# Start-up of the first input projection: order of the x transposes, the weight split in two parts, and the sample columns

A Trainium2 kernel in Tile, reviewed for correctness before it was run.

## The reference

~~~python
import math
import jax, jax.numpy as jnp
from jax import lax
import numpy as np
D_MODEL = 2048
BATCH = 1
SEQ = 512
DEPTH = 1
DEC_BATCH = 8
DEC_SEQ = 4
PAST_LEN = 4096
PAGE_SIZE = 128
M_HEADS = 4
M_WIDTH = D_MODEL
M_HEAD_DIM = M_WIDTH // M_HEADS
M_CHUNK = 64
A_HEADS = 32
A_HEAD_DIM = 64
A_KV_HEADS = 4
A_GROUP = A_HEADS // A_KV_HEADS
A_WIDTH = A_HEADS * A_HEAD_DIM
A_KV_WIDTH = A_KV_HEADS * A_HEAD_DIM
WINDOW = 128
DN_ALPHA = (2.0 * DEPTH) ** 0.25
DN_BETA = (8.0 * DEPTH) ** -0.25
LN_EPS = 1e-5
SPLITS = (M_WIDTH, M_WIDTH, M_WIDTH, M_WIDTH, M_WIDTH,
          A_WIDTH, A_KV_WIDTH, A_KV_WIDTH, A_WIDTH,
          D_MODEL, D_MODEL,
          M_HEADS, M_HEADS)
SPLIT_SCALES = (1.0, 1.0, DN_BETA, 1.0, 1.0,
                1.0, 1.0, DN_BETA, 1.0,
                1.0, 1.0,
                1.0, 1.0)
IN_COLS = sum(SPLITS)
kernel_name = 'hybrid_mlstm_swa_decode_step'
def _layernorm(x, w, b):
    xf = x.astype(jnp.float32)
    mu = jnp.mean(xf, axis=-1, keepdims=True)
    var = jnp.mean(jnp.square(xf - mu), axis=-1, keepdims=True)
    return (xf - mu) * lax.rsqrt(var + LN_EPS) * w.astype(jnp.float32) + b.astype(jnp.float32)
def _alibi_slopes():
    return 2.0 ** (-8.0 * jnp.arange(1, A_HEADS + 1, dtype=jnp.float32) / A_HEADS)
def _in_proj(x, w_in, b_igate, b_fgate):
    B, T, _ = x.shape
    u = jnp.einsum('btd,dc->btc', x, w_in)
    parts = []
    start = 0
    for width in SPLITS:
        parts.append(u[..., start:start + width])
        start += width
    q_m, k_m, v_m, o_m, z_m, q_a, k_a, v_a, z_a, g_m, g_a, i_pre, f_pre = parts
    mh = lambda a: a.reshape(B, T, M_HEADS, M_HEAD_DIM)
    ig = (i_pre + b_igate).astype(jnp.float32)
    lf = jax.nn.log_sigmoid((f_pre + b_fgate).astype(jnp.float32))
    return (mh(q_m), mh(k_m), mh(v_m), o_m, z_m,
            q_a.reshape(B, T, A_KV_HEADS, A_GROUP, A_HEAD_DIM),
            k_a.reshape(B, T, A_KV_HEADS, A_HEAD_DIM),
            v_a.reshape(B, T, A_KV_HEADS, A_HEAD_DIM),
            z_a, g_m, g_a, ig, lf)
def _mlstm_chunk(carry, inp):
    C, n, m = carry
    q, k, v, ig, lf = inp
    L = q.shape[2]
    b = jnp.cumsum(lf, axis=-1)
    causal = jnp.tril(jnp.ones((L, L), dtype=bool))
    log_d = jnp.where(causal, b[..., :, None] - b[..., None, :] + ig[..., None, :], -jnp.inf)
    log_inter = b + m[..., None]
    m_row = jnp.maximum(jnp.max(log_d, axis=-1), log_inter)
    d = jnp.exp(log_d - m_row[..., None])
    inter = jnp.exp(log_inter - m_row)
    s = jnp.einsum('bhtd,bhsd->bhts', q, k) * d
    num = jnp.einsum('bhts,bhsd->bhtd', s, v) + inter[..., None] * jnp.einsum('bhtk,bhkv->bhtv', q, C)
    den = jnp.sum(s, axis=-1) + inter * jnp.einsum('bhtk,bhk->bht', q, n)
    h = num / jnp.maximum(jnp.abs(den), jnp.exp(-m_row))[..., None]
    b_last = b[..., -1]
    log_w = b_last[..., None] - b + ig
    m_new = jnp.maximum(b_last + m, jnp.max(log_w, axis=-1))
    w = jnp.exp(log_w - m_new[..., None])
    decay = jnp.exp(b_last + m - m_new)
    C_new = decay[..., None, None] * C + jnp.einsum('bhsk,bhsv->bhkv', w[..., None] * k, v)
    n_new = decay[..., None] * n + jnp.einsum('bhs,bhsk->bhk', w, k)
    return (C_new, n_new, m_new), h
def _mlstm(q, k, v, ig, lf, C0, n0, m0):
    B, T = q.shape[:2]
    L = math.gcd(M_CHUNK, T)
    nc = T // L
    def to_chunks(a):
        a = a.astype(jnp.float32).reshape((B, nc, L) + a.shape[2:])
        return jnp.moveaxis(jnp.moveaxis(a, 1, 0), 3, 2)
    qc = to_chunks(q) * (M_HEAD_DIM ** -0.5)
    carry0 = (C0.astype(jnp.float32), n0.astype(jnp.float32), m0.astype(jnp.float32))
    (C, n, m), h = lax.scan(_mlstm_chunk, carry0,
                            (qc, to_chunks(k), to_chunks(v), to_chunks(ig), to_chunks(lf)))
    h = jnp.swapaxes(jnp.moveaxis(h, 0, 1), 2, 3).reshape(B, T, M_HEADS, M_HEAD_DIM)
    return h, C, n, m
def _sink_attend(q, k, v, dist, valid, slopes, sinks):
    s = jnp.einsum('...qhgd,...khd->...hgqk', q, k).astype(jnp.float32) * (A_HEAD_DIM ** -0.5)
    s = s - slopes.reshape(A_KV_HEADS, A_GROUP)[:, :, None, None] * dist[..., None, None, :, :].astype(jnp.float32)
    s = jnp.where(valid[..., None, None, :, :], s, -jnp.inf)
    sink = jnp.broadcast_to(sinks.astype(jnp.float32).reshape(A_KV_HEADS, A_GROUP)[:, :, None, None],
                            s.shape[:-1] + (1,))
    p = jax.nn.softmax(jnp.concatenate([s, sink], axis=-1), axis=-1)[..., :-1]
    return jnp.einsum('...hgqk,...khd->...qhgd', p.astype(v.dtype), v)
def _swa_prompt(q, k, v, slopes, sinks):
    B, S = q.shape[:2]
    nb = S // WINDOW
    qb = q.reshape(B, nb, WINDOW, A_KV_HEADS, A_GROUP, A_HEAD_DIM)
    kb = k.reshape(B, nb, WINDOW, A_KV_HEADS, A_HEAD_DIM)
    vb = v.reshape(B, nb, WINDOW, A_KV_HEADS, A_HEAD_DIM)
    pad = ((0, 0), (1, 0), (0, 0), (0, 0), (0, 0))
    kk = jnp.concatenate([jnp.pad(kb, pad)[:, :-1], kb], axis=2)
    vv = jnp.concatenate([jnp.pad(vb, pad)[:, :-1], vb], axis=2)
    qi = jnp.arange(WINDOW)[:, None]
    kj = jnp.arange(2 * WINDOW)[None, :]
    dist = qi + WINDOW - kj
    blk = jnp.arange(nb)[:, None, None]
    valid = (dist >= 0) & (dist < WINDOW) & ((blk > 0) | (kj >= WINDOW))
    out = _sink_attend(qb, kk, vv, dist, valid, slopes, sinks)
    return out.reshape(B, S, A_WIDTH)
def _swa_sample(q, k_new, v_new, k_buf, v_buf, slopes, sinks):
    B, T = q.shape[:2]
    Wb = k_buf.shape[1]
    k_all = jnp.concatenate([k_buf.astype(k_new.dtype), k_new], axis=1)
    v_all = jnp.concatenate([v_buf.astype(v_new.dtype), v_new], axis=1)
    qi = jnp.arange(T)[:, None]
    kj = jnp.arange(Wb + T)[None, :]
    dist = Wb + qi - kj
    valid = (dist >= 0) & (dist < WINDOW)
    out = _sink_attend(q, k_all, v_all, dist, valid, slopes, sinks)
    return out.reshape(B, T, A_WIDTH), k_all[:, T:], v_all[:, T:]
def _merge(x, h_m, o_m, z_m, h_a, z_a, g_m, g_a, mlstm_norm_w, w_proj_m, w_proj_a, w_out, ln_w, ln_b):
    B, T, _ = x.shape
    mu = jnp.mean(h_m, axis=-1, keepdims=True)
    var = jnp.mean(jnp.square(h_m - mu), axis=-1, keepdims=True)
    hn = (h_m - mu) * lax.rsqrt(var + LN_EPS) * mlstm_norm_w.astype(jnp.float32).reshape(M_HEADS, M_HEAD_DIM)
    br_m = hn.reshape(B, T, M_WIDTH) * jax.nn.sigmoid(o_m) * jax.nn.silu(z_m)
    br_a = h_a * jax.nn.silu(z_a)
    y = (jax.nn.sigmoid(g_m) * jnp.einsum('btc,cd->btd', br_m, w_proj_m)
         + jax.nn.sigmoid(g_a) * jnp.einsum('btc,cd->btd', br_a, w_proj_a))
    out = jnp.einsum('btc,cd->btd', y, w_out)
    return _layernorm(DN_ALPHA * x + out, ln_w, ln_b).astype(x.dtype)
def setup_inputs(seed: int = 0) -> dict:
    key = jax.random.key(seed)
    ks = jax.random.split(key, 18)
    f32 = jnp.float32
    wb = min(WINDOW, PAST_LEN)
    col_scale = jnp.concatenate([jnp.full((w,), s, f32) for w, s in zip(SPLITS, SPLIT_SCALES)])
    return {
        'x_prompt': jax.random.normal(ks[0], (BATCH, SEQ, D_MODEL), f32),
        'x_sample': jax.random.normal(ks[1], (DEC_BATCH, DEC_SEQ, D_MODEL), f32),
        'state_mlstm_C': jax.random.normal(ks[2], (DEC_BATCH, M_HEADS, M_HEAD_DIM, M_HEAD_DIM), f32),
        'state_mlstm_n': jax.random.normal(ks[3], (DEC_BATCH, M_HEADS, M_HEAD_DIM), f32),
        'state_mlstm_m': 0.5 * jax.random.normal(ks[4], (DEC_BATCH, M_HEADS), f32),
        'state_attn_k': jax.random.normal(ks[5], (DEC_BATCH, wb, A_KV_HEADS, A_HEAD_DIM), f32),
        'state_attn_v': 0.6 * jax.random.normal(ks[6], (DEC_BATCH, wb, A_KV_HEADS, A_HEAD_DIM), f32),
        'w_in': jax.random.normal(ks[7], (D_MODEL, IN_COLS), f32) * (D_MODEL ** -0.5) * col_scale,
        'b_igate': 0.1 * jax.random.normal(ks[8], (M_HEADS,), f32),
        'b_fgate': jnp.linspace(3.0, 6.0, M_HEADS, dtype=f32) + 0.1 * jax.random.normal(ks[9], (M_HEADS,), f32),
        'mlstm_norm_w': 1.0 + 0.1 * jax.random.normal(ks[10], (M_WIDTH,), f32),
        'attn_sinks': 0.5 * jax.random.normal(ks[11], (A_HEADS,), f32),
        'w_proj_m': jax.random.normal(ks[12], (M_WIDTH, D_MODEL), f32) * (M_WIDTH ** -0.5) * DN_BETA,
        'w_proj_a': jax.random.normal(ks[13], (A_WIDTH, D_MODEL), f32) * (A_WIDTH ** -0.5) * DN_BETA,
        'w_out': jax.random.normal(ks[14], (D_MODEL, D_MODEL), f32) * (D_MODEL ** -0.5) * DN_BETA,
        'ln_w': 1.0 + 0.1 * jax.random.normal(ks[15], (D_MODEL,), f32),
        'ln_b': 0.1 * jax.random.normal(ks[16], (D_MODEL,), f32),
    }
def reference(x_prompt, x_sample, state_mlstm_C, state_mlstm_n, state_mlstm_m, state_attn_k, state_attn_v,
              w_in, b_igate, b_fgate, mlstm_norm_w, attn_sinks, w_proj_m, w_proj_a, w_out, ln_w, ln_b):
    slopes = _alibi_slopes()
    y_p = x_prompt
    for _ in range(DEPTH):
        (q_m, k_m, v_m, o_m, z_m, q_a, k_a, v_a, z_a, g_m, g_a, ig, lf) = _in_proj(y_p, w_in, b_igate, b_fgate)
        Bp, Sp = y_p.shape[:2]
        C0 = jnp.zeros((Bp, M_HEADS, M_HEAD_DIM, M_HEAD_DIM), jnp.float32)
        n0 = jnp.zeros((Bp, M_HEADS, M_HEAD_DIM), jnp.float32)
        m0 = jnp.zeros((Bp, M_HEADS), jnp.float32)
        h_m, C_p, n_p, m_p = _mlstm(q_m, k_m, v_m, ig, lf, C0, n0, m0)
        h_a = _swa_prompt(q_a, k_a, v_a, slopes, attn_sinks)
        buf = min(WINDOW, Sp)
        k_buf_p = k_a[:, Sp - buf:]
        v_buf_p = v_a[:, Sp - buf:]
        y_p = _merge(y_p, h_m, o_m, z_m, h_a, z_a, g_m, g_a, mlstm_norm_w, w_proj_m, w_proj_a, w_out, ln_w, ln_b)
    y_s = x_sample
    for _ in range(DEPTH):
        (q_m, k_m, v_m, o_m, z_m, q_a, k_a, v_a, z_a, g_m, g_a, ig, lf) = _in_proj(y_s, w_in, b_igate, b_fgate)
        h_m, C_s, n_s, m_s = _mlstm(q_m, k_m, v_m, ig, lf, state_mlstm_C, state_mlstm_n, state_mlstm_m)
        h_a, k_buf_s, v_buf_s = _swa_sample(q_a, k_a, v_a, state_attn_k, state_attn_v, slopes, attn_sinks)
        y_s = _merge(y_s, h_m, o_m, z_m, h_a, z_a, g_m, g_a, mlstm_norm_w, w_proj_m, w_proj_a, w_out, ln_w, ln_b)
    return (y_p, y_s, C_p, n_p, m_p, k_buf_p, v_buf_p, C_s, n_s, m_s, k_buf_s, v_buf_s)
_drawn_inputs = setup_inputs
def setup_inputs(seed=0):
    import zlib
    import numpy as np
    out = dict(_drawn_inputs(seed))
    spreads = {}
    factors = {'mlstm_norm_w': 8.0, 'attn_sinks': 8.0, 'w_proj_a': 3.275}
    for name, (base, spread) in spreads.items():
        noise = np.random.default_rng([zlib.crc32(name.encode()), seed]).standard_normal(out[name].shape)
        drawn = base * np.exp(spread * noise) if base else spread * noise
        out[name] = __import__('jax').numpy.asarray(drawn.astype(out[name].dtype))
    for name, factor in factors.items():
        out[name] = (out[name] * factor).astype(out[name].dtype)
    return out
~~~

## The kernel before

This version passed the check below.

Parts that the change does not touch are left out, as marked.

~~~python
from contextlib import ExitStack
import numpy as np
import concourse.bass as bass
from concourse import mybir
F32 = mybir.dt.float32
F32R = mybir.dt.float32r
AF = mybir.ActivationFunctionType
ALU = mybir.AluOpType
D = 2048
SEQ = 512
NB = 8
NTS = 4
NS = NB * NTS
T = SEQ + NS
KT = D // 128
MH = 4
MD = 512
AH = 32
KVH = 4
GRP = 8
HD = 64
QM, KM, VM, OM, ZM, QA, KA, VA_, ZA, GM, GA, GI = (
    0, 2048, 4096, 6144, 8192, 10240, 12288, 12544, 12800, 14848, 16896, 18944)
ALPHA = float(np.float32(2.0 ** 0.25))
EPS = 1e-5
NEG = -1.0e30
MSCALE = float(np.float32(MD ** -0.5))
SLOPES = [float(np.float32(2.0 ** (-8.0 * (h + 1) / AH))) for h in range(AH)]
# ... lines 29 to 50 left out
def build(tc, nc, i, o, dbg=None):
    es = ExitStack()
    with es:
        _build(tc, nc, i, o, es)
def _build(tc, nc, i, o, es):
    PSUM = bass.MemoryType.PSUM
    ALL = slice(0, 128)
    def pool(stack, name, bufs, space=None, side=None):
# ... lines 59 to 62 left out
        return stack.enter_context(tc.tile_pool(name=name, bufs=bufs, **kw))
    y_p, y_s, C_p, n_p, m_p, kb_p, vb_p, C_s, n_s, m_s, kb_s, vb_s = o
    V, A, G, PE = nc.vector, nc.scalar, nc.gpsimd, nc.tensor
    cst = pool(es, "cst", 1, side="left")
    act = pool(es, "act", 8, side="left")
    wr = pool(es, "wr", 3)
    wp = pool(es, "wp", 2)
    evp = pool(es, "ev", 3)
    psB = pool(es, "psB", 4, PSUM)
# ... lines 72 to 77 left out
    def sm():
        return psB.tile([128, 512], F32, tag="sm", name=nm("sm"))
    def ev(n=T):
        return evp.tile([128, n], F32, tag="ev", name=nm("ev"))
    def r32(ap):
        return ap.bitcast(F32)
    def two(ap):
# ... lines 85 to 91 left out
    def tick():
        with ExitStack() as place:
            if state.get("end"):
                place.enter_context(tc.issue_after(state["end"].ins))
# ... lines 96 to 101 left out
    cc = cst.tile([128, C_DIST], F32, name="cc")
    sel = cst.tile([128, 32], F32R, name="sel")
    row_h = cst.tile([68, 4], F32R, name="row_h")
    nc.sync.dma_start(cc[:, C_ID:C_ID + 128], i["consts"][:, C_ID:C_ID + 128])
    ident = cc[:, C_ID:C_ID + 128]
    wn = cst.tile([128, 16], F32, name="wn")
    bi = cst.tile([4, 2], F32, name="bi")
    m0t = cst.tile([4, NB], F32, name="m0t")
    m0 = m0t[:]
    sinkb = cst.tile([128, AH], F32, name="sinkb")
    nsinkb = cst.tile([128, AH], F32, name="nsinkb")
    sinkc = cst.tile([128, 1], F32, name="sinkc")
    mh = cst.tile([128, 8], F32, name="mh")
    ones_r = cst.tile([128, 2], F32R, name="ones_r")
    colT1 = cst.tile([128, 5, 4, 4], F32, name="colT1")
    colT2 = cst.tile([128, 5, 3, 4], F32, name="colT2")
    nM = cst.tile([68, T], F32R, name="nM")
    dcb = cst.tile([128, MH, NB], F32, name="dcb")
    dcc = cst.tile([8, MH], F32, name="dcc")
    m8r = cst.tile([128, 8], F32R, name="m8r")
    d_brm = dr.tile([16, 128, T], F32, name="d_brm")
    d_bra = dr.tile([16, 128, T], F32, name="d_bra")
    d_qa = dr.tile([128, 2, GRP, NS], F32, name="d_qa")
    d_ka = dr.tile([2, 128, T], F32, name="d_ka")
    d_vr = dr.tile([T, 256], F32, name="d_vr")
    d_ks = dr.tile([NS, 256], F32, name="d_ks")
    d_q = dr.tile([16, 128, T], F32, name="d_q")
    d_k = dr.tile([16, 128, T], F32, name="d_k")
    d_v = dr.tile([16, 128, T], F32, name="d_v")
    d_g = dr.tile([16, 128, T], F32, name="d_g")
    d_sgm = dr.tile([16, 128, T], F32, name="d_sgm")
    d_sga = dr.tile([16, 128, T], F32, name="d_sga")
    d_t = dr.tile([16, 128, T], F32, name="d_t")
    d_y = dr.tile([16, 128, T], F32, name="d_y")
    d_o = dr.tile([12, 128, T], F32, name="d_o")
    d_kv = dr.tile([MH, 2, 4, 32, 512], F32, name="d_kv")
    def kview(name):
        return i[name].rearrange("(kt p) c -> p kt c", p=128)
    win = kview("w_in")
    def load_part(raw, wv, c0, half, ks_=slice(0, 8)):
        state["load"] = nc.sync.dma_start(raw[:, ks_], wv[:, half * 8 + ks_.start:half * 8 + ks_.stop, c0:c0 + 128])
    def load_half(wv, c0, half):
        raw = wr.tile([128, 8, 128], F32, tag="raw", name=nm("raw"))
        load_part(raw, wv, c0, half)
        return raw
    def split(raw, p=None, tags=("wh", "wl"), parts=1, behind=None):
        p = p or wp
        wh = p.tile([128, 8, 128], F32R, tag=tags[0], name=nm("wh"))
        wl = p.tile([128, 8, 128], F32R, tag=tags[1], name=nm("wl"))
        n = 8 // parts
        for k in range(0, 8, n):
            with tc.issue_after(behind[k // n].ins) if behind else ExitStack():
                state["cast"] = A.copy(wh[:, k:k + n], raw[:, k:k + n])
            state["split"] = V.tensor_tensor(out=wl[:, k:k + n], in0=raw[:, k:k + n], in1=r32(wh[:, k:k + n]),
                                             op=ALU.subtract)
        return wh, wl
    def products(ps, half, wh, wl, xh, xl, cols, every=8, ks=slice(0, 8)):
        for kk in range(ks.start, ks.stop):
            k = half * 8 + kk
            for n, (a, b) in enumerate(((wh, xh), (wh, xl), (wl, xh))):
                for f, c, w in cols:
                    state["product"] = PE.matmul(ps[f][:, :w], a[:, kk], b(k, c, w),
                                                 start=(k == 0 and n == 0), stop=(k == 15 and n == 2))
            if (k + 1) % every == 0:
                tick()
    EVEN = ((0, 0, 272), (1, 272, 272))
    def bank():
        return psA.tile([128, 512], F32, tag="bank", name=nm("bank"))
    def mm():
        return [bank(), bank()]
    def gemm(wv, c0, xh, xl, cols=EVEN, raws=(None, None), every=8, prio=0, before=None, ps=None, halves_=(0, 1)):
        ps = ps or mm()
        for half in halves_:
            if before:
                before(half)
            raw = raws[half] or load_half(wv, c0, half)
            with tc.high_priority(offset=prio) if prio else ExitStack():
                wh, wl = split(raw)
            products(ps, half, wh, wl, xh, xl, cols, every)
        return ps
    def halves(ps, ap, r=ALL):
        return [(ps[f][r, :HT], ap[:, f * HT:f * HT + HT]) for f in range(2)]
    def hilo(src, hi, lo, eng=None):
        state["x_cast"] = A.copy(hi, src)
        (eng or V).tensor_tensor(out=lo, in0=src, in1=r32(hi), op=ALU.subtract)
    def act_tiles(p, s):
        return [p.tile([128, 4, T], F32R, tag="act", name=nm(s)) for _ in range(4)]
    def whole(tiles):
        return lambda k, c, w: tiles[k // 4][:, k % 4, c:c + w]
    HT = T // 2
    def quad(p, s):
        return [p.tile([128, 8, HT], F32R, tag="act", name=nm(s + n)) for n in "hl"]
    a11, a21 = quad(act, "a11"), quad(act, "a21")
    xk2 = [[act.tile([128, 4, T], F32R, tag="act", name=nm("xk2")) for _ in range(2)] for _ in range(2)]
    def xview(p):
        def of(k, c, w):
            if k < 8:
                return (a11, a21)[c // HT][p][:, k, c % HT:c % HT + w]
            return xk2[p][k // 4 - 2][:, k % 4, c:c + w]
        return of
    xh, xl = xview(0), xview(1)
    esX = ExitStack()
    act2 = pool(esX, "act2", 6, side="left")
    S = {}
    esQ = ExitStack()
    wr2 = pool(esQ, "wr2", 3)
    pe_ = pool(esQ, "pe", 1)
    esG = ExitStack()
    tx = pool(esG, "tx", 1)
    esXr = ExitStack()
    xr = pool(esXr, "xr", 2)
    n2r = tx.tile([128, 8, HT], F32, name="n2r")[:]
    s1r, n3r = (act2.tile([128, 8, HT], F32, tag="act", name=nm("r"))[:] for _ in range(2))
    def two_k(ch):
        return slice(ch * 2, ch * 2 + 2)
    xs_src = i["x_sample"].rearrange("b t d -> (b t) d")
    xp_src = i["x_prompt"][0].rearrange("(t p) d -> p t d", p=128)
    warm = sm()
    for _ in range(20):
        PE.transpose(warm[:, 0:128], ident, ident)
    raw0, xt = [], []
    xs = wr2.tile([128, 8, 128], F32, tag="raw2", name=nm("xs"))
    for q in range(4):
        nc.scalar.dma_start(xs[q * 32:q * 32 + 32, 0:4].rearrange("p a b -> p (a b)"), xs_src[:, q * 512:q * 512 + 512])
    for c0, n in ((0, 256), (256, 256), (512, 512), (1024, 512), (1536, 512)):
        if c0 < 1536:
            t_ = xr.tile([128, 4, n], F32, tag=f"x{n}", name=nm("xr"))[:]
        else:
            t_ = act2.tile([128, 8, HT], F32, tag="act", name=nm("xr"))[:].rearrange("p a b -> p (a b)")
            t_ = blk(t_[:, 0:4 * n])
        xdma = nc.sync.dma_start(t_, xp_src[:, :, c0:c0 + n])
        xt += [t_[:, :, c:c + 128] for c in range(0, n, 128)]
        if c0 == 0:
            raw0.append(wr.tile([128, 8, 128], F32, tag="raw", name=nm("raw")))
            load_part(raw0[0], win, VA_, 0, slice(0, 4))
        elif c0 == 256:
            load_part(raw0[0], win, VA_, 0, slice(4, 8))
        elif c0 == 1024:
            raw0.append(load_half(win, VA_, 1))
    state["load"] = xdma
    graw = blk(xs[:, 4], 2)
    with tc.issue_after(xdma.ins):
        for half in range(2):
            nc.sync.dma_start(graw[:, half].rearrange("p (k c) -> p k c", c=8), win[:, half * 8:half * 8 + 8, GI:GI + 8])
        raw0.append(load_half(win, VA_ + 128, 0))
    gate_w = [wr2.tile([128, 8, 128], F32R, tag="raw2", name=nm("wg")) for _ in range(2)]
    for t_ in gate_w:
        G.memset(r32(t_[:]), 0.0)
    pxs = bank()
    def x_group(g, behind=None):
        for q in range(2):
            k = g * 2 + q
            pt = sm()
            for t in range(4):
                with tc.issue_after(behind.ins) if behind and q == 0 else ExitStack():
                    PE.transpose(pt[:, t * 128:t * 128 + 128], xt[k][:, t], ident)
            if k == 2:
                for c in range(4):
                    PE.transpose(pxs[:, c * 128:c * 128 + 128], xs[:, c], ident)
            if k < 8:
                hilo(pt[:, 0:HT], a11[0][:, k], a11[1][:, k])
                hilo(pt[:, HT:SEQ], a21[0][:, k, 0:SEQ - HT], a21[1][:, k, 0:SEQ - HT])
                if k in (1, 3):
                    state["k", k] = state["x_cast"]
            else:
                hilo(pt[:], xk2[0][k // 4 - 2][:, k % 4, 0:SEQ], xk2[1][k // 4 - 2][:, k % 4, 0:SEQ])
                c = (slice(None), k - 8, slice(0, SEQ - HT))
                state["x_end"] = V.tensor_tensor(out=s1r[c], in0=pt[:, HT:SEQ], in1=s1r[c], op=ALU.subtract)
        if g % 2:
            k4 = slice((g // 2) * 4, (g // 2) * 4 + 4)
            src = pxs[:].rearrange("p (c q t) -> p q c t", c=4, q=4)[:, g // 2]
            if g < 4:
                hilo(src, *(a21[p][:, k4, SEQ - HT:HT] for p in range(2)))
                for ch in (g - 1, g):
                    ks_ = two_k(ch)
                    for r_, (h_, l_) in ((n2r, a11), (s1r, a21)):
                        G.tensor_tensor(out=r_[:, ks_], in0=r32(h_[:, ks_]), in1=r32(l_[:, ks_]), op=ALU.add)
                    G.tensor_tensor(out=n3r[:, ks_], in0=n2r[:, ks_], in1=s1r[:, ks_], op=ALU.add)
            else:
                hilo(src, *(xk2[p][g // 2 - 2][:, :, SEQ:T] for p in range(2)))
                c = (slice(None), slice(k4.start - 8, k4.stop - 8), slice(SEQ - HT, HT))
                V.tensor_tensor(out=s1r[c], in0=src, in1=s1r[c], op=ALU.subtract)
    ps0 = mm()
    for g in range(2):
        x_group(g)
    w0 = split(raw0[0], parts=2, behind=(state["k", 1], state["k", 3]))
    products(ps0, 0, *w0, xh, xl, EVEN, ks=slice(0, 4))
    for g in range(2, 4):
        x_group(g, state["product"] if g == 2 else None)
    products(ps0, 0, *w0, xh, xl, EVEN, ks=slice(4, 8))
    for g in range(4, 8):
        x_group(g)
    x_cast = state["x_cast"]
    esXr.close()
    t544 = pool(esG, "t544", 13)
    def t5(dt=F32, n=T):
        return t544.tile([128, n], dt, tag="t544", name=nm("t"))
    G.memset(mh[:], -0.5)
    V.tensor_scalar(ones_r[:], cc[:, 0:2], 0.0, 0.5, op0=ALU.mult, op1=ALU.add)
    for t_ in (row_h, nM):
        G.memset(r32(t_[:]), 0.0)
    for q in (0, 32, 64):
        A.copy(row_h[q:q + 4], cc[q:q + 4, C_ID + q:C_ID + q + 4])
    V.memset(r32(m8r[:]), 0.0)
    def small_loads():
        with tc.issue_after(state["load"].ins):
            nc.sync.dma_start(bi[:, 0:1], i["b_igate"].unsqueeze(1))
            nc.sync.dma_start(bi[:, 1:2], i["b_fgate"].unsqueeze(1))
            nc.sync.dma_start(m0, i["state_mlstm_m"].rearrange("b h -> h b"))
            nc.sync.dma_start(cc[:, 128:C_DIST], i["consts"][:, 128:C_DIST])
        for _ in range(3):
            yield
        with tc.issue_after(state["load"].ins):
            nc.sync.dma_start(wn[:], i["mlstm_norm_w"].rearrange("(a p) -> p a", p=128))
            nc.sync.dma_start(sinkb[:], i["attn_sinks"].partition_broadcast(128))
            nc.sync.dma_start(sinkc[:], i["attn_sinks"].unsqueeze(1).to_broadcast([AH, NTS]))
        for _ in range(3):
            yield
        with tc.issue_after(state["cast"].ins):
            A.copy(sel[:], cc[:, C_SEL:C_SEL + 32])
            for q in (0, 2):
                A.copy(m8r[q * 32:q * 32 + 32], cc[q * 32:q * 32 + 32, C_M8:C_M8 + 8])
    def gates_half(ps, half):
        raw = graw[:, half].rearrange("p (k c) -> p k c", c=8)
        wa, wb = gate_w
        for g in range(2):
            src = raw[:, :, g * 4:g * 4 + 4]
            hi = wa[:, :, g * 32:g * 32 + 4]
            with tc.issue_after(x_cast.ins):
                A.copy(hi, src)
                A.copy(wb[:, :, g * 32:g * 32 + 4], src)
            V.tensor_tensor(out=wa[:, :, 64 + g * 32:68 + g * 32], in0=src, in1=r32(hi), op=ALU.subtract)
        for kk in range(8):
            k = half * 8 + kk
            for n, (a, b) in enumerate(((wa, xh), (wb, xl))):
                for f, c, w in EVEN:
                    PE.matmul(ps[f][:, :w], a[:, kk], b(k, c, w),
                              start=(k == 0 and n == 0), stop=(k == 15 and n == 1))
    def gates(ps):
        def row(n=T):
# ... lines 342 to 348 left out
        for p_, (u_, v_), (ig_, fg_) in zip(ps, *(
                [(a[:, c:c + HT], b[:, c:c + HT]) for c in (0, HT)] for a, b in ((u, u2), (ig, fg)))):
            A.copy(u_, p_[64:68, :HT])
            A.copy(v_, p_[96:100, :HT])
            V.scalar_tensor_tensor(ig_, p_[0:4, :HT], bi[:, 0:1], u_, op0=ALU.add, op1=ALU.add)
            V.scalar_tensor_tensor(fg_, p_[32:36, :HT], 0.0, v_, op0=ALU.add, op1=ALU.add)
# ... lines 355 to 361 left out
        yield
        with tc.issue_after(state["cast"].ins):
            A.activation(e7, f7, AF.Abs)
        A.activation(e7, e7, AF.Exp, scale=-1.0)
        yield
        with tc.issue_after(state["split"].ins):
            V.tensor_scalar(d7, e7, 2.0, None, op0=ALU.add)
        V.reciprocal(d7, d7)
# ... lines 370 to 381 left out
        for _ in range(3):
            yield
        with tc.issue_after(state["split"].ins):
            V.tensor_tensor_scan(c, rst, lf, 0.0, ALU.mult, ALU.add)
        ap = lf
        V.tensor_tensor(out=ap, in0=ig, in1=c, op=ALU.subtract)
        yield
        V.tensor_copy(d0[:, 128:SEQ:128], c[:, 127:SEQ - 1:128])
# ... lines 390 to 431 left out
        yield
        A.copy(nM[0:4], M)
        for q in (32, 64):
            V.tensor_tensor(out=M, in0=M, in1=r32(nM[q - 32:q - 28]), op=ALU.subtract)
            A.copy(nM[q:q + 4], M)
            yield
        reps = []
# ... lines 439 to 460 left out
    def attn_values(kk, vt):
# ... lines 462 to 468 left out
        vr, vs = ev(512), t5(n=128)
        A.copy(vr[:], pt[:])
        V.tensor_copy(vs[:32], pt2[:32, 0:128])
        nc.sync.dma_start(d_vr[0:SEQ, cs].rearrange("(b p) c -> p b c", p=128), blk(vr[:]))
# ... lines 473 to 486 left out
    def x_sums():
        for ch in range(4):
            ks_ = two_k(ch)
            G.tensor_tensor(out=n2r[:, ks_], in0=n2r[:, ks_], in1=s1r[:, ks_], op=ALU.subtract)
            if ch % 2:
                yield
        for name, r_ in (("s1", s1r), ("n3", n3r), ("n2", n2r)):
            h_, l_ = S[name] = quad(act2, name)
            for ch in range(4):
                ks_ = two_k(ch)
                with tc.issue_after(state["x_end"].ins):
                    if name == "n3":
                        A.activation(h_[:, ks_], r_[:, ks_], AF.Copy, scale=-1.0)
                        V.scalar_tensor_tensor(l_[:, ks_], r_[:, ks_], -1.0, r32(h_[:, ks_]), op0=ALU.mult,
                                               op1=ALU.subtract)
                    else:
                        hilo(r_[:, ks_], h_[:, ks_], l_[:, ks_])
                if ch % 2:
                    yield
        while not state.get("plain_done"):
            yield
        s4 = S["s4"] = quad(act, "s4")
        for ch in range(4):
            ks_ = two_k(ch)
            k0 = (ch * 2) % 4
            h12, l12 = (r32(xk2[p][ch // 2][:, k0:k0 + 2, 0:HT]) for p in range(2))
            V.tensor_tensor(out=n2r[:, ks_], in0=h12, in1=n2r[:, ks_], op=ALU.subtract)
            V.tensor_tensor(out=n2r[:, ks_], in0=n2r[:, ks_], in1=l12, op=ALU.add)
            hilo(n2r[:, ks_], s4[0][:, ks_], s4[1][:, ks_])
            yield
    def ahead_of_sums():
# ... lines 518 to 521 left out
    for kk in range(2):
        ps = gemm(win, VA_ + kk * 128, xh, xl, raws=((None, raw0[1]), (raw0[2], None))[kk], every=4, prio=500 * kk,
                  before=gates_between if kk else None, ps=[sm(), sm()] if kk else ps0, halves_=(0, 1) if kk else (1,))
        if kk == 0:
            sums_ = x_sums()
# ... lines 527 to 530 left out
        with ahead_of_sums():
            for p_, v_ in halves(ps, vt):
                A.copy(v_, p_)
        spawn(attn_values(kk, vt))
    state["plain_done"] = True
# ... lines 536 to 541 left out
    XS = [quarter(a11), quarter(S["s1"]), quarter(S["n2"]), side_by_side(xk2, 0), quarter(S["n3"]), quarter(S["s4"]),
          side_by_side(xk2, HT)]
    BANK = [0, 1, 2, 0, 2, 1, 2]
    def raw2():
        return wr2.tile([128, 8, 128], F32, tag="raw2", name=nm("raw2"))
# ... lines 547 to 552 left out
    def prepare(w, n):
        def add(out, a, b):
            if w.get("acc") and out == a and n != 2:
                G.dma_start(out=w[out][:], in_=w[b][:], accum_op=ALU.add)
            else:
# ... lines 558 to 561 left out
        elif n == 2:
            add("b11", "t1", "b22")
        w["hl", n] = split(w[("b11", "t1", "b11", "b21", "b12", "b22", "b21")[n]])
        if n == (1 if w.get("acc") else 3):
            add("b12", "b12", "b22")
        elif n == (3 if w.get("acc") else 4):
            add("b21", "b21", "b11")
    def half_product(w, n):
        if n < 3:
            w["bank", n] = bank()
        ps = w["bank", BANK[n]][:, :HT]
        wh, wl = w.pop(("hl", n))
        x, first = w["x"][n], n in (0, 1, 2)
        for k in range(8):
            for p in range(2):
                PE.matmul(ps, wh[:, k], x(p, k), start=(first and k == 0 and p == 0), stop=False, skip_group_check=True)
        for k in range(8):
            state["end"] = PE.matmul(ps, wl[:, k], x(0, k), start=False, stop=(k == 7), skip_group_check=True)
    def gather(w, n):
        A0, D0, B0 = (w["bank", b][:, :HT] if ("bank", b) in w else None for b in range(3))
        sc = w["scale"]
        if n == 0:
            w["p1"] = pe_.tile([128, HT], F32, tag="p1", name=nm("p1"))
# ... lines 585 to 591 left out
        if n == 1:
            A.activation(c11, D0, AF.Copy, scale=sc)
            G.tensor_tensor(out=c22, in0=p1, in1=c11, op=ALU.subtract)
        elif n == 2:
            V.scalar_tensor_tensor(c12, B0, sc, p1, op0=ALU.mult, op1=ALU.subtract)
        elif n == 3:
            A.activation(c11, A0, AF.Copy, scale=sc)
# ... lines 599 to 602 left out
        else:
            V.scalar_tensor_tensor(c21, B0, sc, p1, op0=ALU.mult, op1=ALU.subtract)
    AHEAD = 400
    def paired(work, plain=None):
# ... lines 607 to 611 left out
        for at, (w, n) in enumerate(steps):
            while ready < min(at + 3, len(steps)):
                with tc.high_priority(offset=AHEAD), tc.issue_after(plain.ins) if plain else ExitStack():
                    prepare(*steps[ready])
                ready += 1
            p = at // 7 + 1
            if p < len(work):
                if n == 3:
                    load_a(work[p])
                elif n == 4:
                    load_b(work[p])
            if n == 2 and "early" in w:
                w["early"]()
            half_product(w, n)
# ... lines 626 to 629 left out
            tick()
    esB, esP = ExitStack(), ExitStack()
    bp = {}
    def open_attention():
# ... lines 634 to 637 left out
    def btile(p, shape, tag, dt=F32):
        return bp[p].tile(shape, dt, tag=tag, name=nm(tag))
    def scores_tile():
        return btile("bs", [128, 4, 256], "s")
    def kv_head(kvh):
        kk, r = kvh // 2, (kvh % 2) * 64
        raw = scores_tile()
        kraw = raw[:, 0:2].rearrange("p a b -> p (a b)")
        vraw = blk(raw[:, 2])
        for half in (0, 64):
            nc.sync.dma_start(kraw[half:half + 64], d_ka[kk, r:r + 64, 0:SEQ])
        nc.sync.dma_start(vraw, d_vr[0:SEQ, kvh * 64:kvh * 64 + 64].rearrange("(b p) c -> p b c", p=128))
        k1, k2 = btile("b1", [128, SEQ], "k1", F32R), btile("b1", [128, SEQ], "k2", F32R)
        VA = btile("b1", [128, 4, 128], "VA", F32R)
        hilo(kraw, k1[:], k2[:])
        hilo(vraw, VA[:, :, 0:64], VA[:, :, 64:128])
        return k1, k2, VA
    def attention(k, qs, sz, kv):
        k1, k2, VA = kv
        hT = btile("b1", [128, SEQ], "hT")
        st = []
        for a in range(2):
# ... lines 660 to 664 left out
            for j in range(4):
                if j % 2 == 0:
                    pp = sm()
                w0 = 128 if j == 0 else 0
                c0, k0 = (j % 2) * 256, max(j - 1, 0) * 128
                for n, kx in enumerate((k1, k2)):
                    PE.matmul(pp[:, c0 + w0:c0 + 256], qs[a][:, j * 128:j * 128 + 128], kx[:, k0:k0 + 256 - w0],
                              start=(n == 0), stop=(n == 1))
                V.tensor_tensor_reduce(s_[:, j, w0:256], pp[:, c0 + w0:c0 + 256], nb[:, w0:256], 1.0, nsinkb[:, h],
                                       ALU.add, ALU.min, accum_out=mn[:, j:j + 1])
            st.append((s_, mx, mn, sums, h))
# ... lines 676 to 692 left out
        for a in range(2):
# ... lines 694 to 697 left out
            fh, fl = s_[:, :, 0:128], s_[:, :, 128:256]
            A.copy(fh.bitcast(F32R), blk(pt[:]))
            V.tensor_tensor(out=fl.bitcast(F32R), in0=blk(pt[:]), in1=fh, op=ALU.subtract)
            up = bp["upper"][:].unsqueeze(1).to_broadcast([128, 4, 128])
            both = []
            for e, f in ((G, fh), (V, fl)):
                p_ = btile("bt", [128, 7, 128], "P", F32R)
                e.tensor_tensor(out=p_[:, 0:7:2], in0=f, in1=up, op=ALU.mult)
                e.tensor_tensor(out=p_[:, 1:7:2], in0=f[:, 1:4], in1=r32(p_[:, 2:7:2]), op=ALU.subtract)
                both.append(p_)
            ps_.append(both)
            yield
        for a in range(2):
            yield
            po = sm()
            for b in range(4):
                n = 256 if b < 3 else 128
                for m, p_ in enumerate(ps_[a]):
                    PE.matmul(po[:, b * 128:b * 128 + n], VA[:, b], p_[:, 2 * b:2 * b + n // 128],
                              start=(b == 0 and m == 0), stop=(b == 3 and m == 1), skip_group_check=True)
            rows_ = slice(a * 64, a * 64 + 64)
            A.copy(hT[rows_], po[64:128])
            V.tensor_tensor(out=hT[rows_], in0=po[0:64], in1=hT[rows_], op=ALU.add)
            if a == 0:
# ... lines 722 to 729 left out
    def end_qz(k):
        def end(o1, o2):
            until(lambda: state["open"] and state["done"] == k)
            qs = []
            with tc.high_priority(offset=AHEAD):
                for a in range(2):
                    q = btile("bq", [128, T], "q", F32R)
                    own, oth = slice(a * 64, a * 64 + 64), slice(64 - a * 64, 128 - a * 64)
                    A.activation(q[own], o1[own], AF.Copy, scale=-0.125)
                    V.scalar_tensor_tensor(q[oth], o1[own], -0.125, r32(q[own]), op0=ALU.mult, op1=ALU.subtract)
                    qs.append(q)
            p0 = (k // 4 % 2) * 64
# ... lines 742 to 756 left out
    def attentions():
# ... lines 758 to 766 left out
        state["ca"] = pool(esP, "ca", 1).tile([128, 388], F32, name="ca")
# ... lines 768 to 786 left out
        state["samples"] = True
    esT = ExitStack()
    def sample_attention():
        t1, t2 = pool(esT, "t1", 1), pool(esT, "t2", 1)
        gas = t1.tile([128, 16, NS], F32, name="gas")
        qraw = t1.tile([128, 2, GRP, NS], F32, name="qraw")
        qas = t1.tile([128, 2, NB, GRP, NTS], F32, name="qas")
        kas = t1.tile([128, 2, NS], F32, name="kas")
        vas = t1.tile([32, 256], F32, name="vas")
        kb = t1.tile([128, NB, 256], F32, name="kb")
        vb = t1.tile([128, NB, 256], F32, name="vb")
        E = t1.tile([128, NB, 132], F32, name="E")
        En = t1.tile([128, 9 * NS], F32, name="En")
        G.memset(En[:], 0.0)
        st = t1.tile([128, 4, NB], F32, name="sast")
# ... lines 802 to 812 left out
        yield
        with tc.issue_after(state["split"].ins):
            for j in range(2):
                V.tensor_scalar(qas[:, j], qraw[:, j].rearrange("p g (b t) -> p b g t", t=NTS), 0.125, None, op0=ALU.mult)
# ... lines 817 to 819 left out
        def keysT(b2_):
            kTs = []
            for bb in range(2):
# ... lines 823 to 825 left out
                kT = t1.tile([128, 2, 128], F32, tag=f"kT{bb}", name=nm("kT"))
                A.copy(kT[:].rearrange("p a b -> p (a b)"), pk[:, 0:256])
                kTs.append(kT)
            return kTs
# ... lines 830 to 851 left out
        for b in range(NB):
            with tc.issue_after(state["cast"].ins):
                A.activation(E[:, b], E[:, b], AF.Exp, bias=st[:, 0, b:b + 1], accum_out=st[:, 1, b:b + 1])
            if b % 2:
# ... lines 856 to 863 left out
        def weightsT(b2_):
            PTs = []
            for bb in range(2):
# ... lines 867 to 871 left out
                PT = p_.tile([128, 2, 128], F32, tag=f"{t_}{bb}", name=nm("PT"))
                A.copy(PT[:, 0], pt[:, 0:128])
                V.tensor_copy(PT[:32, 1], pt[:32, 128:256])
                PTs.append(PT)
            return PTs
        def values_of(b2_, PTs):
# ... lines 878 to 883 left out
            O = t2.tile([128, 2, HD], F32, tag="O", name=nm("O"))
# ... lines 885 to 912 left out
    def layernorm_rows(n, den, em, parts, hn, w):
        s = w.tile([128, 16], F32, tag="lns", name=nm("lns"))[:n]
        st = w.tile([128, 2, 6], F32, tag="lnst", name=nm("lnst"))[:n]
        V.scalar_tensor_tensor(s[:, 0:1], den, -1.0, em, op0=ALU.mult, op1=ALU.max)
        V.tensor_tensor(out=s[:, 0:1], in0=den, in1=s[:, 0:1], op=ALU.max)
        V.reciprocal(s[:, 0:1], s[:, 0:1])
        for n_, part in enumerate(parts):
            V.bn_stats(st[:, n_], part)
        V.bn_aggr(s[:, 2:4], st[:, 0:len(parts)])
        V.scalar_tensor_tensor(s[:, 4:5], s[:, 3:4], s[:, 0:1], s[:, 0:1], op0=ALU.mult, op1=ALU.mult)
        V.tensor_scalar(s[:, 4:5], s[:, 4:5], EPS, None, op0=ALU.add)
# ... lines 924 to 926 left out
        c0 = 0
        for part in parts:
            w_ = part.shape[-1]
            A.activation(hn[:, c0:c0 + w_], part, AF.Identity, bias=s[:, 7:8], scale=s[:, 6:7])
            c0 += w_
    esS = ExitStack()
    sp = {}
    def open_samples():
        for name, bufs in (("s1p", 1), ("sC", 2), ("sw", 2), ("sv", 2)):
            sp[name] = pool(esS, name, bufs)
    def st1(shape, tag, dt=F32, p="s1p"):
        return sp[p].tile(shape, dt, tag=tag, name=nm(tag))
    def rep_tile():
        return r32(st1([128, 512], "rep", F32R)[:])
    def w512():
        return st1([128, 512], "w")
    def rows_to(h, n, t_):
        for q in range(4):
            nc.sync.dma_start(d_kv[h, n, :, q * 8:q * 8 + 8, :],
                              r32(t_[q * 32:q * 32 + 32]))
    def load_kv(h, g):
        kb, vb = st1([128, 128], "KB", F32R, "sv"), st1([128, 512], "VB", F32R, "sv")
        nc.sync.dma_start(r32(kb[:]), d_kv[h, 0, g].rearrange("p (c x) -> c p x", c=4))
        nc.sync.dma_start(r32(vb[:]), d_kv[h, 1, g].unsqueeze(0).to_broadcast([4, 32, 512]))
        return kb, vb
    def load_C(h, b):
        ct = sp["sC"].tile([128, 4, 512], F32, tag="C", name=nm("C"))
        nc.sync.dma_start(ct[:], i["state_mlstm_C"][b, h].rearrange("(c p) v -> p c v", p=128))
        return ct
    def sample_prep(h, r):
        qs = st1([128, 4, NS], "qs", p="sw")
        ks_, vs = (st1([128, 4, NS], t_) for t_ in ("ks", "vs"))
        hc = slice(h * 4, h * 4 + 4)
        for t_, d_ in ((qs, d_q), (ks_, d_k), (vs, d_v)):
            nc.sync.dma_start(t_[:], d_[hc, :, SEQ:T].rearrange("c p t -> p c t"))
        nh_ = w512()
# ... lines 963 to 966 left out
        rep = rep_tile()
        G.tensor_copy(rep.rearrange("p (c r t) -> p c r t", c=4, r=4), ks_[:].unsqueeze(2).to_broadcast([128, 4, 4, NS]))
        yield
        pS, pb = sm(), sm()
# ... lines 971 to 980 left out
        Pst = st1([128, NS], "Pst", F32R)
        A.copy(Pst[:], ds[:])
        V.tensor_tensor(out=Pst[64:128], in0=ds[64:128], in1=r32(Pst[64:128]), op=ALU.subtract)
        wcol = colT2[:, 4, 2, h:h + 1]
# ... lines 985 to 1099 left out
    def samples():
# ... lines 1101 to 1110 left out
        for k in range(PF):
            st = pf.tile([128, T], F32, tag="pf", name=nm("pf"))
# ... lines 1113 to 1205 left out
    def t5(dt=F32):
        return t544.tile([128, 512], dt, tag="t544", name=nm("t"))
    def f5(dt=F32):
        return wA2.tile([128, 512], dt, tag="f5", name=nm("f"))
    vh = wA1.tile([128, 4, 2, 258], F32R, name="vh")
    vl = wA1.tile([128, 4, 2, 258], F32R, name="vl")
    ph = wA1.tile([128, 1280], F32R, name="ph")
    pl = wA1.tile([128, 1280], F32R, name="pl")
    dm = wA1.tile([128, 1280], F32, name="dm")
    npc = wA1.tile([128, 16], F32, name="npc")
    G.memset(r32(vh[:, :, :, 256:258]), 1.0)
    G.memset(r32(vl[:, :, :, 256:258]), 0.0)
    POFF = [0, 512, 896, 1152]
# ... lines 1219 to 1225 left out
    def keys(h, c, kt):
# ... lines 1227 to 1232 left out
        kwh = wA2.tile([128, 512], F32R, tag="kwh", name=nm("kwh"))
        kwl = wA2.tile([128, 512], F32R, tag="kwl", name=nm("kwl"))
# ... lines 1235 to 1343 left out
    def c5t():
        return c5.tile([128, T], F32, tag="c5", name=nm("c5"))
# ... lines 1346 to 1367 left out
    def operand_sums(src, to, p):
        def load(k):
            t_ = tx.tile([128, 2, T], F32, tag="tx", name=nm("tx"))
# ... lines 1371 to 1392 left out
    def c6t():
        return c6.tile([128, T], F32, tag="c6", name=nm("c6"))
    def merged(ct, plain=False):
        sg, tt = (c6t() if plain and ct % 2 else c5t()), (ev() if plain else c6t())
        with tc.issue_after(state["load"].ins):
            nc.sync.dma_start(sg[:], d_sgm[ct])
            nc.sync.dma_start(tt[:], d_t[ct])
        def merge(parts):
            for f, p_ in enumerate(parts):
                V.tensor_tensor(out=sg[:, f * HT:f * HT + HT], in0=p_, in1=sg[:, f * HT:f * HT + HT], op=ALU.mult)
# ... lines 1403 to 1405 left out
    M = {}
# ... lines 1407 to 1412 left out
    XM = operands(bm_, M)
# ... lines 1414 to 1428 left out
    def back():
        for k in range(14):
            t_ = tx.tile([128, T], F32, tag="ty", name=nm("ty"))
# ... lines 1432 to 1446 left out
    Y = {}
# ... lines 1448 to 1458 left out
    z0 = d0.tile([128, 4, 512], F32, name="z0")
    zs = d0.tile([128, 512], F32, name="zs")[:]
    stt = d0.tile([128, 5, 4, 6], F32, name="stt")
    mv = d0.tile([128, 5, 4], F32, name="mv")
# ... lines 1463 to 1470 left out
    def load_ln():
        for name in ("ln_w", "ln_b"):
            state[name] = pk.tile([128, D], F32, tag="pk", name=nm("pk"))
            nc.sync.dma_start(state[name][:], i[name].partition_broadcast(128))
    CUT = ((0, 0, 256), (1, 256, 288))
# ... lines 1476 to 1490 left out
    def stats(lo, hi, c4):
        for t in range(lo, min(hi, 4)):
            V.bn_stats(stt[:, t, c4], zcol(c4 * 512, 512)[:, t])
    def evac(ot, ps, parts=(0, 1)):
        for f, c, w in CUT:
            if f in parts:
# ... lines 1497 to 1571 left out
    def fetch(lo, hi):
        t_ = pk.tile([128, 3, T], F32, tag="pk", name=nm("pk"))
# ... lines 1574 to 1588 left out
    YM = operands((yh_, yl_), Y)
# ... lines 1590 to 1599 left out
    state["zr"] = d1.tile([128, 4, 1536], F32, name="zr")
# ... lines 1601 to 1609 left out
    w3 = [[wD.tile([128, 8, G3, 128], F32R, name=nm("w3")) for p in range(2)] for half in range(2)]
# ... lines 1611 to 1634 left out
    def room(tag):
        return wp.tile([128, 8, 128], F32, tag=tag, name=nm("room"))[:].rearrange("p a b -> p (a b)")
# ... lines 1637 to 1649 left out
_INS = ["x_prompt", "x_sample", "state_mlstm_C", "state_mlstm_n", "state_mlstm_m", "state_attn_k", "state_attn_v",
        "w_in", "b_igate", "b_fgate", "mlstm_norm_w", "attn_sinks", "w_proj_m", "w_proj_a", "w_out", "ln_w", "ln_b"]
_OUTS = [(1, SEQ, D), (NB, NTS, D), (1, MH, MD, MD), (1, MH, MD), (1, MH), (1, 128, KVH, HD), (1, 128, KVH, HD),
         (NB, MH, MD, MD), (NB, MH, MD), (NB, MH), (NB, 128, KVH, HD), (NB, 128, KVH, HD)]
def kernel(**inputs):
# ... lines 1655 to 1659 left out
    for name in _INS:
        a = np.ascontiguousarray(inputs[name])
        arrays[f"in_{name}"] = a
        args[name] = nc.dram_tensor(f"in_{name}", a.shape, mybir.dt.from_np(a.dtype), kind="ExternalInput").ap()
    c = constants()
    arrays["in_consts"] = c
    args["consts"] = nc.dram_tensor("in_consts", c.shape, F32, kind="ExternalInput").ap()
    outs = [nc.dram_tensor(f"out_{n}", s, F32, kind="ExternalOutput").ap() for n, s in enumerate(_OUTS)]
# ... lines 1668 to 1672 left out
~~~

## The change

The change lets the first projection's matmuls begin sooner. The transposed sample columns are evacuated already in the first x group, so the products for k = 0 and 1 can run before the second group. The first weight half is split by an explicit `split_part` in two pieces, placed with `issue_after` between the x casts on the Scalar engine. The later start of the gate casts now hangs on the last prompt cast, `state["x_last"]`.

~~~diff
--- before.py
+++ after.py
@@ -143,18 +143,16 @@
     def load_half(wv, c0, half):
         raw = wr.tile([128, 8, 128], F32, tag="raw", name=nm("raw"))
         load_part(raw, wv, c0, half)
         return raw
-    def split(raw, p=None, tags=("wh", "wl"), parts=1, behind=None):
+    def split_part(raw, wh, wl, ks):
+        state["cast"] = A.copy(wh[:, ks], raw[:, ks])
+        state["split"] = V.tensor_tensor(out=wl[:, ks], in0=raw[:, ks], in1=r32(wh[:, ks]), op=ALU.subtract)
+    def split(raw, p=None, tags=("wh", "wl")):
         p = p or wp
         wh = p.tile([128, 8, 128], F32R, tag=tags[0], name=nm("wh"))
         wl = p.tile([128, 8, 128], F32R, tag=tags[1], name=nm("wl"))
-        n = 8 // parts
-        for k in range(0, 8, n):
-            with tc.issue_after(behind[k // n].ins) if behind else ExitStack():
-                state["cast"] = A.copy(wh[:, k:k + n], raw[:, k:k + n])
-            state["split"] = V.tensor_tensor(out=wl[:, k:k + n], in0=raw[:, k:k + n], in1=r32(wh[:, k:k + n]),
-                                             op=ALU.subtract)
+        split_part(raw, wh, wl, slice(0, 8))
         return wh, wl
     def products(ps, half, wh, wl, xh, xl, cols, every=8, ks=slice(0, 8)):
         for kk in range(ks.start, ks.stop):
             k = half * 8 + kk
@@ -247,52 +245,60 @@
     gate_w = [wr2.tile([128, 8, 128], F32R, tag="raw2", name=nm("wg")) for _ in range(2)]
     for t_ in gate_w:
         G.memset(r32(t_[:]), 0.0)
     pxs = bank()
-    def x_group(g, behind=None):
+    def x_group(g, behind=None, cast=None):
         for q in range(2):
             k = g * 2 + q
             pt = sm()
             for t in range(4):
                 with tc.issue_after(behind.ins) if behind and q == 0 else ExitStack():
                     PE.transpose(pt[:, t * 128:t * 128 + 128], xt[k][:, t], ident)
-            if k == 2:
+            if k == 1:
                 for c in range(4):
                     PE.transpose(pxs[:, c * 128:c * 128 + 128], xs[:, c], ident)
             if k < 8:
-                hilo(pt[:, 0:HT], a11[0][:, k], a11[1][:, k])
+                with tc.issue_after(cast.ins) if cast and q == 0 else ExitStack():
+                    hilo(pt[:, 0:HT], a11[0][:, k], a11[1][:, k])
                 hilo(pt[:, HT:SEQ], a21[0][:, k, 0:SEQ - HT], a21[1][:, k, 0:SEQ - HT])
-                if k in (1, 3):
-                    state["k", k] = state["x_cast"]
             else:
                 hilo(pt[:], xk2[0][k // 4 - 2][:, k % 4, 0:SEQ], xk2[1][k // 4 - 2][:, k % 4, 0:SEQ])
+                state["x_last"] = state["x_cast"]
                 c = (slice(None), k - 8, slice(0, SEQ - HT))
                 state["x_end"] = V.tensor_tensor(out=s1r[c], in0=pt[:, HT:SEQ], in1=s1r[c], op=ALU.subtract)
-        if g % 2:
+        if g in (0, 3, 5, 7):
             k4 = slice((g // 2) * 4, (g // 2) * 4 + 4)
             src = pxs[:].rearrange("p (c q t) -> p q c t", c=4, q=4)[:, g // 2]
             if g < 4:
                 hilo(src, *(a21[p][:, k4, SEQ - HT:HT] for p in range(2)))
-                for ch in (g - 1, g):
-                    ks_ = two_k(ch)
-                    for r_, (h_, l_) in ((n2r, a11), (s1r, a21)):
-                        G.tensor_tensor(out=r_[:, ks_], in0=r32(h_[:, ks_]), in1=r32(l_[:, ks_]), op=ALU.add)
-                    G.tensor_tensor(out=n3r[:, ks_], in0=n2r[:, ks_], in1=s1r[:, ks_], op=ALU.add)
             else:
                 hilo(src, *(xk2[p][g // 2 - 2][:, :, SEQ:T] for p in range(2)))
                 c = (slice(None), slice(k4.start - 8, k4.stop - 8), slice(SEQ - HT, HT))
                 V.tensor_tensor(out=s1r[c], in0=src, in1=s1r[c], op=ALU.subtract)
+        if g in (1, 3):
+            for ch in (g - 1, g):
+                ks_ = two_k(ch)
+                for r_, (h_, l_) in ((n2r, a11), (s1r, a21)):
+                    G.tensor_tensor(out=r_[:, ks_], in0=r32(h_[:, ks_]), in1=r32(l_[:, ks_]), op=ALU.add)
+                G.tensor_tensor(out=n3r[:, ks_], in0=n2r[:, ks_], in1=s1r[:, ks_], op=ALU.add)
     ps0 = mm()
-    for g in range(2):
-        x_group(g)
-    w0 = split(raw0[0], parts=2, behind=(state["k", 1], state["k", 3]))
-    products(ps0, 0, *w0, xh, xl, EVEN, ks=slice(0, 4))
+    def first_products(k0, k1):
+        products(ps0, 0, *w0, xh, xl, EVEN, ks=slice(k0, k1))
+    w0 = [wp.tile([128, 8, 128], F32R, tag=t_, name=nm("wh")) for t_ in ("wh", "wl")]
+    x_group(0)
+    with tc.issue_after(state["x_cast"].ins):
+        split_part(raw0[0], *w0, slice(0, 4))
+    first_products(0, 2)
+    x_group(1, cast=state["cast"])
+    first_products(2, 4)
+    with tc.issue_after(state["x_cast"].ins):
+        split_part(raw0[0], *w0, slice(4, 8))
     for g in range(2, 4):
-        x_group(g, state["product"] if g == 2 else None)
-    products(ps0, 0, *w0, xh, xl, EVEN, ks=slice(4, 8))
+        x_group(g, behind=state["product"] if g == 2 else None)
+    first_products(4, 8)
     for g in range(4, 8):
         x_group(g)
-    x_cast = state["x_cast"]
+    x_cast = state["x_last"]
     esXr.close()
     t544 = pool(esG, "t544", 13)
     def t5(dt=F32, n=T):
         return t544.tile([128, n], dt, tag="t544", name=nm("t"))
~~~

## The check

The check is the build for the chip, then a run in the instruction-level simulator with its race detector on. The run must end, and the outputs must be finite and agree with the reference within bounds. The ways it can end:

A. it passes
B. a data race: two accesses to the same memory (SBUF, PSUM or DRAM) that nothing orders, a PSUM bank conflict among them
C. a semaphore race: a wait that different increments can meet, or an increment or clear that is not ordered with a wait and can change what the wait sees
D. deadlock or hang: instructions wait on each other for ever, whether the build finds the cycle, the simulator stops, or the run times out
E. NaN or inf turns up in an output or on the way
F. wrong values: finite, but they differ from the reference by more than the check allows
G. a read of memory that was never written or still holds another tile's data, or an access out of bounds
H. the build refuses the kernel: no space, an operand or instruction that the hardware rules do not allow, or a check of the builder such as low-precision accumulation
I. the chip stops the program with an error

## The review, before the run

**Sample columns (the riskiest move).** `xview` gives `first_products(0, 2)` the slice `a21[p][:, k, 0:272]`.
- Columns 0:240 come from the group's own `hilo`. Columns 240:272 come from the `src` evacuation, which ran at g = 1 and now runs at g = 0.
- For g in (0, 3, 5, 7), `g // 2` is 0, 1, 2, 3, so each quarter of `pxs` is taken exactly once. `k4` is 0:4, 4:8, 8:12 and 12:16.
- The transposes into `pxs` moved from k = 2 to k = 1, so they are traced in group 0 before that group's evacuation. All four columns `xs[:, c]` were loaded by the scalar-queue DMAs traced earlier.
- The g = 0 evacuation fills k = 0..3, which covers `first_products(0, 2)` and `(2, 4)`. The g = 3 evacuation fills k = 4..7 before `first_products(4, 8)`. No read of unwritten bytes remains.

**GpSimd sums.** They moved to `if g in (1, 3)`, below the evacuation block.
- At g = 1 they read k = 0..3 of `a11` and `a21`. Groups 0 and 1 wrote these, and the sample part was written at g = 0.
- At g = 3 they read k = 4..7, and that group's evacuation is traced first.
- The k ≥ 8 subtraction into `s1r` still follows both sets of sums. g = 5 and g = 7 index `xk2[p][0]` and `xk2[p][1]`, as before.

**Weight tiles.** `w0` takes one "wh" and one "wl" slot of `wp` (2 bufs), first written by the first `split_part`.
- Products for k = 0..3 read only elements 0:4 of `wh` and `wl`. Elements 4:8 are written before `first_products(4, 8)`.
- Both raw parts are loaded by `load_part` well before. Tile derives the waits from these accesses.
- `w0` is now a list, and it is only unpacked with `*w0`.

**Accumulation.** `ps0` still gets k = 0..15 in order, with `start` only at k = 0, n = 0 and `stop` at k = 15, n = 2. Transposes between the products go to other banks. The arithmetic is the same as before. The `tick()` at k = 7 is still hit once.

**Ordering edges.** Each `issue_after` points to an instruction traced earlier on the same engine.
- On Scalar the order is group 0 casts, sample cast, weight cast 0:4, group 1 casts, weight cast 4:8.
- On PE, group 2 waits behind the last product of `first_products(2, 4)`. That product needs only groups 0 and 1 and the first weight piece. No edge runs forward, so there is no cycle.

**PSUM slots.** `sm` has four buffers, used by `warm`, pt0, pt1 and pt2. pt3 takes the slot of `warm`, and pt4 takes that of pt0, whose readers do not depend on pt4. In "bank", `pxs` is still first written before `ps0`. `pxs` is held until the g = 7 evacuation, as before.

**`x_cast`.** It is now the cast of k = 15 rather than the g = 7 sample cast. It only places the gate casts. Their data dependencies, and the release of `pxs`, do not need the old edge. `state["x_last"]` is set for every k ≥ 8, so it exists when read.

**PSUM sharing.** The Scalar and Vector reads of `pt` and `pxs` have the same form as before. PE finishes all writes to `pxs` before the first read, and Tile tracks the bank.

**Least trust.** `split` loses `parts` and `behind`. A caller in the omitted lines that still passes them would fail at build, but every visible remaining caller passes one argument. The second risk is the scheduler's choice over slots after the shift in order, and the counts above leave room.

Chances: A 0.91, B 0.015, C 0.01, D 0.02, E 0.005, F 0.015, G 0.01, H 0.01, I 0.005.

Forecast: A

## The result

The version passed the check.

## An earlier try

An earlier version of this change read memory that it had not written, or went out of bounds:

~~~text
RuntimeError: Attempt to read data for sbuf tensor a21h_3_114 (id: 25) accessed memory that's partially uninitialized
~~~

From that version to this one:

~~~diff
--- before.py
+++ after.py
@@ -247,50 +247,52 @@
         G.memset(r32(t_[:]), 0.0)
     pxs = bank()
     def x_group(g, behind=None, cast=None):
         for q in range(2):
             k = g * 2 + q
             pt = sm()
             for t in range(4):
                 with tc.issue_after(behind.ins) if behind and q == 0 else ExitStack():
                     PE.transpose(pt[:, t * 128:t * 128 + 128], xt[k][:, t], ident)
-            if k == 2:
+            if k == 1:
                 for c in range(4):
                     PE.transpose(pxs[:, c * 128:c * 128 + 128], xs[:, c], ident)
             if k < 8:
                 with tc.issue_after(cast.ins) if cast and q == 0 else ExitStack():
                     hilo(pt[:, 0:HT], a11[0][:, k], a11[1][:, k])
                 hilo(pt[:, HT:SEQ], a21[0][:, k, 0:SEQ - HT], a21[1][:, k, 0:SEQ - HT])
             else:
                 hilo(pt[:], xk2[0][k // 4 - 2][:, k % 4, 0:SEQ], xk2[1][k // 4 - 2][:, k % 4, 0:SEQ])
                 state["x_last"] = state["x_cast"]
                 c = (slice(None), k - 8, slice(0, SEQ - HT))
                 state["x_end"] = V.tensor_tensor(out=s1r[c], in0=pt[:, HT:SEQ], in1=s1r[c], op=ALU.subtract)
-        if g % 2:
+        if g in (0, 3, 5, 7):
             k4 = slice((g // 2) * 4, (g // 2) * 4 + 4)
             src = pxs[:].rearrange("p (c q t) -> p q c t", c=4, q=4)[:, g // 2]
             if g < 4:
                 hilo(src, *(a21[p][:, k4, SEQ - HT:HT] for p in range(2)))
-                for ch in (g - 1, g):
-                    ks_ = two_k(ch)
-                    for r_, (h_, l_) in ((n2r, a11), (s1r, a21)):
-                        G.tensor_tensor(out=r_[:, ks_], in0=r32(h_[:, ks_]), in1=r32(l_[:, ks_]), op=ALU.add)
-                    G.tensor_tensor(out=n3r[:, ks_], in0=n2r[:, ks_], in1=s1r[:, ks_], op=ALU.add)
             else:
                 hilo(src, *(xk2[p][g // 2 - 2][:, :, SEQ:T] for p in range(2)))
                 c = (slice(None), slice(k4.start - 8, k4.stop - 8), slice(SEQ - HT, HT))
                 V.tensor_tensor(out=s1r[c], in0=src, in1=s1r[c], op=ALU.subtract)
+        if g in (1, 3):
+            for ch in (g - 1, g):
+                ks_ = two_k(ch)
+                for r_, (h_, l_) in ((n2r, a11), (s1r, a21)):
+                    G.tensor_tensor(out=r_[:, ks_], in0=r32(h_[:, ks_]), in1=r32(l_[:, ks_]), op=ALU.add)
+                G.tensor_tensor(out=n3r[:, ks_], in0=n2r[:, ks_], in1=s1r[:, ks_], op=ALU.add)
     ps0 = mm()
     def first_products(k0, k1):
         products(ps0, 0, *w0, xh, xl, EVEN, ks=slice(k0, k1))
     w0 = [wp.tile([128, 8, 128], F32R, tag=t_, name=nm("wh")) for t_ in ("wh", "wl")]
     x_group(0)
-    split_part(raw0[0], *w0, slice(0, 4))
+    with tc.issue_after(state["x_cast"].ins):
+        split_part(raw0[0], *w0, slice(0, 4))
     first_products(0, 2)
     x_group(1, cast=state["cast"])
     first_products(2, 4)
     with tc.issue_after(state["x_cast"].ins):
         split_part(raw0[0], *w0, slice(4, 8))
     for g in range(2, 4):
         x_group(g, behind=state["product"] if g == 2 else None)
     first_products(4, 8)
     for g in range(4, 8):
~~~

## Why

The riskiest place is the first read of `a21`. `HT` is 272, so `SEQ - HT` is 240. Each group's own `hilo` fills only columns 0:240 of `a21[p][:, k]`. Columns 240:272 hold the sample tokens and come from `pxs`. In `EVEN` the second piece starts at 272, so `xview` returns `a21[p][:, k, 0:272]`. `first_products(0, 2)` therefore needs both writers before it.

The earlier try shows this. It already called `first_products(0, 2)` after `x_group(0)`, but it transposed the samples at `if k == 2:` and evacuated them under `if g % 2:`, both in group 1. When k = 0 was multiplied, columns 240:272 had no writer traced ahead of the read. The tool reported: "Attempt to read data for sbuf tensor a21h_3_114 (id: 25) accessed memory that's partially uninitialized". The name fits the hi half of `a21`, and "partially" fits 32 columns of 272. The version before the change was safe because it ran two whole groups before any product.

The passing version moves both steps. `if k == 1:` puts the transposes in group 0, and `if g in (0, 3, 5, 7):` evacuates at its end. At g = 0, `k4` is 0:4, so one evacuation serves k = 0 to 3. At g = 3 it serves k = 4 to 7, before `first_products(4, 8)`. `g // 2` takes 0, 1, 2, 3 once each, so no quarter of `pxs` is lost or repeated. Moving the evacuation alone and leaving `if k == 2:` would have read `pxs` before its transposes (not run).

The GpSimd sums had to leave that block. Under the new condition they would have run at g = 0 with `ch in (g - 1, g)`, that is -1 and 0. Chunk 1 would never have been summed (not run). The separate `if g in (1, 3):` covers chunks 0 to 3, each after its `a11` and `a21` data. The later `in1=s1r[c]` subtractions for k from 8 come after them.

The weight halves hold because `split_part(raw0[0], *w0, slice(0, 4))` precedes every product with k below 4, and the second part precedes `first_products(4, 8)`. The accumulation in `ps0` is still k in order, with `start` only at k = 0 and n = 0. The skill page "PSUM — Partial Sum Buffer" says such a start clears the written bits of its whole bank in the quadrants it writes. The two halves of `ps0` and `pxs` are separate tiles of one bank each, so none of them disturbs another.

The ordering edges close no cycle. The `a11` cast of k = 2 waits behind the first weight cast, which needs the first part of `raw0[0]` and itself waits behind group 0's sample cast. The x loads need no slot freed by a cast: `xr` has two buffers, with two tiles per tag, and the last load uses `act2`. Group 2's first transposes wait behind the last product of `first_products(2, 4)`, which needs groups 0 and 1 and the first weight piece.

The evidence does not settle everything. The earlier try also lacked the `issue_after` around the first `split_part`, so nothing shows whether that edge is needed for correctness. By the code it places work on one engine and carries no data. No timing is shown either.

## On a chip

Whether the first matmuls start sooner on a chip is left open: nothing shown measures it, and the `issue_after` edges only place instructions. How closely the F32R hi and lo products agree on silicon also rests on nothing shown.

## The review in hindsight

The review was right, and the deciding step was its first paragraph. It split `a21[p][:, k, 0:272]` into columns 0:240 and 240:272, found a writer for each, and placed both before `first_products(0, 2)`. That is exactly where the earlier try failed. It also checked that `g // 2` takes each quarter of `pxs` once, and that the sums stayed behind their inputs.

One sentence is too strong: "On Scalar the order is group 0 casts, sample cast, weight cast 0:4, group 1 casts, weight cast 4:8". The edge to the first weight cast is given only under `if cast and q == 0` and covers only the Scalar cast of k = 2 into `a11`. The k = 3 casts of group 1 have no such edge and may be scheduled differently. The verdict does not depend on it, since the data dependencies order the products.

## What to carry to other kernels

When consumers are moved ahead of part of a producer loop, list every writer of the slice they read, because one slice may be filled by two steps that run in different trips. Move the whole chain together: here the transposes into `pxs`, the evacuation, and the trip condition. Code that shared the old condition must be checked against the new trip numbers.
